# A change to a kernel

A Trainium2 kernel in Tile. Each change is traced through the code before it is run; then its result is given, and at the end why.

## The inputs

From the reference program:

~~~python
D_MODEL = 2048
BATCH = 1
SEQ = 256
DEPTH = 2
MIX_WIDTH = D_MODEL
N_MLSTM_HEADS = 4
MLSTM_HEAD_DIM = MIX_WIDTH // 2 // N_MLSTM_HEADS
MLSTM_WIDTH = N_MLSTM_HEADS * MLSTM_HEAD_DIM
N_RET_HEADS = 4
RET_HEAD_DIM = MIX_WIDTH // 2 // N_RET_HEADS
RET_WIDTH = N_RET_HEADS * RET_HEAD_DIM
CONV_WIDTH = 4
GATE_SOFTCAP = 15.0
CHUNK = 128
ROPE_BASE = 10000.0
EVEN_IN_WIDTH = 4 * MLSTM_WIDTH + 2 * N_MLSTM_HEADS + 4 * RET_WIDTH
N_ATTN_HEADS = 16
ATTN_HEAD_DIM = MIX_WIDTH // N_ATTN_HEADS
N_IDX_HEADS = 16
IDX_HEAD_DIM = 64
MAX_TOPK = 256
Q_BLOCK = 128
ODD_IN_WIDTH = (N_ATTN_HEADS * ATTN_HEAD_DIM + 2 * ATTN_HEAD_DIM
                + N_IDX_HEADS * IDX_HEAD_DIM + IDX_HEAD_DIM + N_IDX_HEADS)
REL_BUCKETS = 32
REL_MAX_DISTANCE = 128
D_FF = 4 * D_MODEL
N_EVEN = (DEPTH + 1) // 2
N_ODD = DEPTH // 2
EPS = 1e-6
kernel_name = "hybrid_mlstm_retention_dsa_trunk"
_drawn_inputs = setup_inputs
def setup_inputs(seed: int = 0) -> dict:
    key = jax.random.key(seed)
    ks = jax.random.split(key, 20)
    f32 = jnp.float32
    nrm = lambda k, shp: jax.random.normal(k, shp, f32)
    gate_b = jnp.concatenate([
        0.1 * nrm(ks[10], (N_EVEN, N_MLSTM_HEADS)),
        jnp.linspace(3.0, 6.0, N_MLSTM_HEADS, dtype=f32)[None, :] + 0.1 * nrm(ks[11], (N_EVEN, N_MLSTM_HEADS)),
    ], axis=-1)
    return {
        "x": nrm(ks[0], (BATCH, SEQ, D_MODEL)),
        "c": nrm(ks[1], (BATCH, D_MODEL)),
        "ada_w": nrm(ks[2], (DEPTH, D_MODEL, 6 * D_MODEL)) * D_MODEL ** -0.5,
        "ada_b": 0.01 * nrm(ks[3], (DEPTH, 6 * D_MODEL)),
        "norm1_g": 1.0 + 0.02 * nrm(ks[4], (DEPTH, D_MODEL)),
        "norm2_g": 1.0 + 0.02 * nrm(ks[5], (DEPTH, D_MODEL)),
        "mlp_w1": nrm(ks[6], (DEPTH, D_MODEL, D_FF)) * D_MODEL ** -0.5,
        "mlp_w2": nrm(ks[7], (DEPTH, D_FF, D_MODEL)) * D_FF ** -0.5,
        "even_w_in": nrm(ks[8], (N_EVEN, D_MODEL, EVEN_IN_WIDTH)) * D_MODEL ** -0.5,
        "even_conv_w": nrm(ks[9], (N_EVEN, CONV_WIDTH, 2 * MLSTM_WIDTH)) * CONV_WIDTH ** -0.5,
        "even_gate_b": gate_b,
        "even_head_norm_g": 1.0 + 0.02 * nrm(ks[12], (N_EVEN, N_MLSTM_HEADS + N_RET_HEADS, MLSTM_HEAD_DIM)),
        "even_w_out": nrm(ks[13], (N_EVEN, MIX_WIDTH, D_MODEL)) * MIX_WIDTH ** -0.5,
        "odd_w_in": nrm(ks[14], (N_ODD, D_MODEL, ODD_IN_WIDTH)) * D_MODEL ** -0.5,
        "odd_q_norm_g": 1.0 + 0.02 * nrm(ks[15], (N_ODD, ATTN_HEAD_DIM)),
        "odd_k_norm_g": 1.0 + 0.02 * nrm(ks[16], (N_ODD, ATTN_HEAD_DIM)),
        "odd_w_out": nrm(ks[17], (N_ODD, MIX_WIDTH, D_MODEL)) * MIX_WIDTH ** -0.5,
        "rel_bias": 0.5 * nrm(ks[18], (REL_BUCKETS, N_ATTN_HEADS)),
    }
def setup_inputs(seed=0):
    import zlib
    import numpy as np
    out = dict(_drawn_inputs(seed))
    spreads = {}
    factors = {'norm1_g': 3.724,
     'even_head_norm_g': 6.058,
     'odd_q_norm_g': 8.0,
     'odd_k_norm_g': 8.0,
     'rel_bias': 4.139}
    for name, (base, spread) in spreads.items():
        noise = np.random.default_rng([zlib.crc32(name.encode()), seed]).standard_normal(out[name].shape)
        drawn = base * np.exp(spread * noise) if base else spread * noise
        out[name] = __import__('jax').numpy.asarray(drawn.astype(out[name].dtype))
    for name, factor in factors.items():
        out[name] = (out[name] * factor).astype(out[name].dtype)
    return out
~~~

## The kernel

This version passes the check below. Parts that the changes do not touch are left out, as marked.

~~~python
import math
from contextlib import ExitStack
import numpy as np
import concourse.bass as bass
import concourse.tile as tile
from concourse import mybir
from concourse._compat import with_exitstack
F32 = mybir.dt.float32
F32R = mybir.dt.float32r
I32 = mybir.dt.int32
AF = mybir.ActivationFunctionType
OP = mybir.AluOpType
AX = mybir.AxisListType
PSUM = bass.MemoryType.PSUM
DRAM = bass.MemoryType.DRAM
P = 128
T = 256
D = 2048
KT = D // P
DFF = 8192
EPS = 1e-6
NEG = -3.0e38
TAKEN = -3.4e38
# ... lines 24 to 28 left out
def _cuts(d):
    out, o = {}, 0
    for n, w in d.items():
        out[n] = (o, w)
        o += w
    return out, o
# ... lines 35 to 38 left out
    cneg = np.where(j[None, :] >= p[:, None], 0.0, -1.0e30)
    tri = np.where(p[None, :] >= p[:, None], 1.0, 0.0)
# ... lines 41 to 68 left out
def bcast(ap, n):
    a = [list(s) for s in ap.ap]
    return bass.AP(tensor=ap.tensor, offset=ap.offset, ap=[a[0], [0, n]] + a[1:])
def back(ap):
    a = [list(s) for s in ap.ap]
    return bass.AP(tensor=ap.tensor, offset=ap.offset + a[1][1] - 1, ap=[a[0], [-1, a[1][1]]])
@with_exitstack
def tile_trunk(ctx: ExitStack, tc: tile.TileContext, io, out):
    nc = tc.nc
    V, S, G, PE, SP = nc.vector, nc.scalar, nc.gpsimd, nc.tensor, nc.sync
    keep = ctx.enter_context(tc.tile_pool(name="keep", bufs=1))
    hsp = ctx.enter_context(tc.tile_pool(name="hsp", bufs=18))
    wp = ctx.enter_context(tc.tile_pool(name="wp", bufs=3))
    tmp = ctx.enter_context(tc.tile_pool(name="tmp", bufs=3))
    small = ctx.enter_context(tc.tile_pool(name="small", bufs=4))
    lin = ctx.enter_context(tc.tile_pool(name="lin", bufs=4, space=PSUM))
    mix = ctx.enter_context(tc.tile_pool(name="mix", bufs=1, space=PSUM))
    dram = ctx.enter_context(tc.tile_pool(name="dram", bufs=1, space=DRAM))
    free = [0, 1, 2, 3]
    def bank(which=None):
        if which is None:
            which = free.pop(0)
            free.append(which)
        return mix.tile([P, 512], F32, tag=f"M{which}", name=f"M{which}")
    def lbank():
        return lin.tile([P, 512], F32, tag="L", name="L")
    def sums(n):
        return [lbank() if i < 4 else bank(i - 4) for i in range(n)]
    def mm(o, a, b, start=True, stop=True):
        PE.matmul(o, a, b, start=start, stop=stop, skip_group_check=True)
    c0o, c0w = _cuts(_C0)
    c0 = keep.tile([P, c0w], F32, name="c0")
    SP.dma_start(c0, io["c0"])
    ident, ones = c0[:, 0:128], c0[:, 128:256]
    one1 = c0[:, 128:129]
    epsc = keep.tile([P, 1], F32, name="epsc")
    V.memset(epsc, EPS)
    adab = io["ada_b"].rearrange("l (r p) -> l r p", p=P)
    prm = keep.tile([P, 384], F32, name="prm")
    x = io["x"][0]
    xT = keep.tile([P, KT, T], F32, name="xT")
    mod = [keep.tile([P, 96], F32, name=f"mod{l}") for l in range(2)]
    acol = keep.tile([P, 2, 2, KT], F32, name="acol")
    cond = keep.tile([P, KT], F32, name="cond")
# ... lines 113 to 122 left out
    def load_rows(i):
        r = tmp.tile([P, P], F32, tag="rows", bufs=1, name="rows")
        o = 0
        for ap, n in rows_of[i]:
            SP.dma_start(r[o:o + n, :], ap)
            o += n
        return r, o
    def put_rows(i, r, n):
        b = bank()
        PE.transpose(b[:, 0:n], r[0:n, :], ident[0:n, 0:n])
        V.tensor_copy(prm[:, i * 128:i * 128 + n], b[:, 0:n])
    bada = [prm[:, 0:96], prm[:, 128:224]]
    hng = prm[:, 112:128]
    ngain = {(0, 0): prm[:, 224:240], (0, 1): prm[:, 240:256],
             (1, 0): prm[:, 256:272], (1, 1): prm[:, 272:288]}
    convw = prm[:, 288:352]
    qng, kng = prm[:, 352:353], prm[:, 353:354]
    def newton(y, v, a):
        V.tensor_tensor(a, y, y, op=OP.mult)
        V.scalar_tensor_tensor(a, a, -0.5, v, op0=OP.mult, op1=OP.mult)
        V.scalar_tensor_tensor(y, a, 1.5, y, op0=OP.add, op1=OP.mult)
    def rsqrt(y, v, n):
        a = small.tile([P, 16], F32, tag="rs_a", name="rs_a")[:, :n]
        V.tensor_scalar(y.bitcast(I32), v.bitcast(I32), 1, None, op0=OP.logical_shift_right)
        V.tensor_scalar(y.bitcast(I32), y.bitcast(I32), -1, 0x5F3759DF, op0=OP.mult, op1=OP.add)
        for _ in range(3):
            newton(y, v, a)
    def st(n, tag):
        return small.tile([P, 16], F32, tag=tag, name=tag)[:, :n]
    def spread(cols, which=None):
        dg = tmp.tile([P, T], F32, tag="diag", bufs=2, name="diag")
        for t in range(2):
            V.tensor_scalar(dg[:, t * P:(t + 1) * P], ident, cols[:, t:t + 1], None, op0=OP.mult)
        b = bank(which)
        mm(b[:, 0:T], ones, dg)
        return b[:, 0:T]
    def hs_tile():
        return hsp.tile([P, 2 * T], F32R, tag="hs", name="hs")
    def split_to_hs(src):
        h = hs_tile()
        S.copy(h[:, 0:T], src)
        V.tensor_tensor(h[:, T:2 * T], src, h[:, 0:T].bitcast(F32), op=OP.subtract)
        return h
    def wsplit(raw, n):
        wh = wp.tile([P, 1024], F32R, tag="wh", name="wh")
        wl = wp.tile([P, 1024], F32R, tag="wl", name="wl")
        S.copy(wh[:, :n], raw[:, :n])
        V.tensor_tensor(wl[:, :n], raw[:, :n], wh[:, :n].bitcast(F32), op=OP.subtract)
        return wh, wl
    def wload(W, k0, kper, cols):
        w = sum(c1 - c0_ for c0_, c1 in cols)
        raw = wp.tile([P, 1024], F32, tag="raw", bufs=4, name="raw")
        rv = raw[:, :kper * w].rearrange("p (k c) -> p k c", k=kper)
        o = 0
        for a, b in cols:
            SP.dma_start(rv[:, :, o:o + b - a],
                         W[k0 * P:(k0 + kper) * P, a:b].rearrange("(k p) c -> p k c", p=P))
            o += b - a
        return wsplit(raw, kper * w)
    def tmul(o, h, wh, wl, c, m, start, stop):
        mm(o[0:m, 0:2 * T], wh[:, c:c + m], h[:, 0:2 * T], start=start, stop=False)
        mm(o[0:m, 0:T], wl[:, c:c + m], h[:, 0:T], start=False, stop=stop)
    def linear(W, nk, kper, cols, hget, plan, evac, banks, stag=1, fill=None):
        w = sum(b - a for a, b in cols)
        bs = [None] * len(plan)
        batch = []
        steps = list(range(0, nk, kper))
        for i, k0 in enumerate(steps):
# ... lines 191 to 207 left out
            batch = []
    def nmul2(q):
        qs = slice(q * T, (q + 1) * T)
        def f(o, h, wh, wl, c, m, start, stop):
            mm(o[0:m, qs], wh[:, c:c + m], h[:, 0:T], start=start, stop=False)
            mm(o[0:m, qs], wh[:, c:c + m], h[:, T:2 * T], start=False, stop=False)
            mm(o[0:m, qs], wl[:, c:c + m], h[:, 0:T], start=False, stop=stop)
        return f
    PAIRS = [[(0, P), (P, P)], [(2 * P, P), (3 * P, P)]]
    def linear_n(W, nk, kper, c0_, hget, evac, fill=None):
        bs = [lbank() for _ in range(2)]
        for k0 in range(0, nk, kper):
            wh, wl = wload(W, k0, kper, [(c0_, c0_ + 512)])
            if fill is not None:
                fill()
            for t in range(2):
                for kk in range(kper):
                    k = k0 + kk
                    nmul(bs[t], hget(k), t, wh[:, kk * 512:(kk + 1) * 512], wl[:, kk * 512:(kk + 1) * 512],
                         k == 0, k == nk - 1)
        for t in range(2):
            evac(t, bs[t])
    def nmul(o, h, t, wh, wl, start, stop):
        hi = h[:, t * P:(t + 1) * P]
        lo = h[:, T + t * P:T + (t + 1) * P]
        mm(o, hi, wh, start=start, stop=False)
        mm(o, hi, wl, start=False, stop=False)
        mm(o, lo, wh, start=False, stop=stop)
    def put_sum(dst, b, m=P):
        t = tmp.tile([P, T], F32, tag="half", name="half")
        S.copy(t[0:m], b[0:m, T:2 * T])
        V.tensor_tensor(dst, b[0:m, 0:T], t[0:m], op=OP.add)
    def row_sums(dst, tiles, func=AF.Copy):
        b = bank()
        for i, t in enumerate(tiles):
            PE.transpose(b[:, i * P:(i + 1) * P], t, ident)
        for i in range(len(tiles)):
            j = tmp.tile([P, P], F32, tag="junk", bufs=2, name="junk")
            S.activation(j, b[:, i * P:(i + 1) * P], func, accum_out=dst[:, i:i + 1])
    def ada_cols(l, acc, c):
        cs = st(KT, "adac")
        for q in range(4):
            row_sums(cs[:, 4 * q:4 * q + 4], [acc[:, j * P:(j + 1) * P] for j in range(4 * q, 4 * q + 4)])
        V.tensor_tensor(mod[l][:, c * KT:(c + 1) * KT], cs, bada[l][:, c * KT:(c + 1) * KT], op=OP.add)
        if c in (1, 4):
            n = c // 3
            V.scalar_tensor_tensor(acol[:, l, n, :], mod[l][:, c * KT:(c + 1) * KT], 1.0, ngain[l, n],
                                   op0=OP.add, op1=OP.mult)
    def ada_steps(chunks):
        for l, c in chunks:
            acc = wp.tile([P, D], F32, tag="acc", bufs=1, name="acc")
            for kr in range(KT):
                for hf in range(2):
                    r = wp.tile([P, 1024], F32, tag="ada", bufs=2, name="ada")
# ... lines 262 to 271 left out
    class Fill:
        def __init__(self, chunks, slots):
            self.g = ada_steps(chunks)
            self.n = 32 * len(chunks)
            self.rate = self.n / max(1, slots - 2)
            self.due = 0.0
            self.done = 0
        def __call__(self):
            self.due += self.rate
            while self.done < min(self.n, int(self.due)):
                next(self.g)
                self.done += 1
        def flush(self):
            for _ in self.g:
                pass
    def shift(l, c):
        return mod[l][:, c * KT:(c + 1) * KT]
    class Norm:
        def __init__(self):
            self.acc = tmp.tile([P, T], F32, tag="ssq", bufs=1, name="ssq")
            self.n = 0
            self.last = None
        def add(self, k):
            s = tmp.tile([P, T], F32, tag="sq", bufs=2, name="sq")
            S.activation(s, xT[:, k, :], AF.Square)
            if self.n == 0:
                w = st(1, "warm")
                S.activation(w, epsc, AF.Sqrt)
                V.tensor_copy(self.acc, s)
            elif self.n < KT - 1:
                V.tensor_tensor(self.acc, self.acc, s, op=OP.add)
            else:
                self.last = s
            self.n += 1
        def finish(self, l, n):
            b = bank()
            mm(b[:, 0:T], ones, self.acc, start=True, stop=False)
            mm(b[:, 0:T], ones, self.last, start=False, stop=True)
            y, v, a = (tmp.tile([P, T], F32, tag=f"nm{i}", bufs=1, name="nm") for i in range(3))
            S.activation(y, b[:, 0:T], AF.Sqrt, scale=1.0 / D, bias=epsc)
            V.tensor_scalar(v, b[:, 0:T], 1.0 / D, EPS, op0=OP.mult, op1=OP.add)
            V.reciprocal(y, y)
            newton(y, v, a)
            rb = y
            sh = shift(l, 3 * n)
            hs = []
            for k in range(KT):
                t = tmp.tile([P, T], F32, tag="half", name="half")
                V.scalar_tensor_tensor(t, xT[:, k, :], acol[:, l, n, k:k + 1], rb, op0=OP.mult, op1=OP.mult)
                h = hs_tile()
                S.activation(h[:, 0:T], t, AF.Identity, bias=sh[:, k:k + 1])
                V.scalar_tensor_tensor(h[:, T:2 * T], t, sh[:, k:k + 1], h[:, 0:T].bitcast(F32),
                                       op0=OP.add, op1=OP.subtract)
                hs.append(h)
            return hs
    def residual(W, nk, hget, gate, norm, groups, stag, fill):
        k0 = 0
        for plan, banks in groups:
            n = sum(len(tl) for tl in plan)
            first = [k0 + sum(len(tl) for tl in plan[:j]) for j in range(len(plan))]
            def evac(j, b, plan=plan, first=first):
                for q in range(2):
                    k = first[j] + (q if len(plan[j]) == 2 else 0)
                    V.scalar_tensor_tensor(xT[:, k, :], b[:, q * T:(q + 1) * T], gate[:, k:k + 1], xT[:, k, :],
                                           op0=OP.mult, op1=OP.add)
                    if norm is not None and (q == 1 or len(plan[j]) == 2):
                        norm.add(k)
            linear(W, nk, 1, [(k0 * P, (k0 + n) * P)], hget, plan, evac, banks, stag=stag, fill=fill)
            k0 += n
    def out_groups():
        plan = [[(2 * j * P, P), ((2 * j + 1) * P, P)] for j in range(4)]
        return [(plan, lambda j: lbank())] * 2
    def mlp_groups():
        plan = [[(6 * P, P), (7 * P, P)]] + [[(j * P, P)] for j in range(6)]
        plan = plan[1:] + plan[:1]
        return [(plan, lambda j: lbank() if j < 4 else bank(j - 4))] * 2
    def mlp(l, hs, fill1, fill2, norm):
        with ExitStack() as es:
            zp = es.enter_context(tc.tile_pool(name=f"z{l}", bufs=1))
            z = [None] * (DFF // P)
            rot_ = [0]
            def banks1(j):
                rot_[0] += 1
                i = rot_[0] % 7
                return lbank() if i < 4 else bank(i - 4)
            free[:] = [3]
            for g in range(DFF // 512):
                def evac(j, b, g=g):
                    a = tmp.tile([P, T], F32, tag="half", name="half")
                    put_sum(a, b)
                    zt = zp.tile([P, T], F32, tag=f"z{4 * g + j}", name="z")
                    V.scalar_tensor_tensor(zt, a, 0.0, a, op0=OP.max, op1=OP.mult)
                    z[4 * g + j] = zt
# ... lines 365 to 373 left out
    wE = io["even_w_in"][0]
    v_of = {}
    hs = [None] * KT
    mixs = ExitStack()
    vp = mixs.enter_context(tc.tile_pool(name="vp", bufs=3))
    def vtile():
        v = vp.tile([P, 2, 2, 260], F32, tag="v", name="v")
        G.memset(v[:, :, :, 256:257], 1.0)
        return v
    def put_v(v, t, b):
        S.copy(v[:, t, :, 0:256], b.rearrange("p (h c) -> p h c", h=2))
    with ExitStack() as es:
        sp0 = es.enter_context(tc.tile_pool(name="start", bufs=1))
        r0, n0 = load_rows(0)
        xn = sp0.tile([P, 2, D], F32, tag="ar", bufs=3, name="xn")
        for t in range(2):
            SP.dma_start(xn[:, t, :], x[t * P:(t + 1) * P, :])
        put_rows(0, r0, n0)
        e = st(KT, "ce")
        S.activation(e, prm[:, 96:112], AF.Exp, scale=-1.0)
        V.tensor_scalar(e, e, 1.0, None, op0=OP.add)
        V.reciprocal(e, e)
        V.tensor_tensor(cond, e, prm[:, 96:112], op=OP.mult)
        for i in (1, 2):
            r, n = load_rows(i)
            put_rows(i, r, n)
        ss, v, r = st(2, "nv"), st(2, "nw"), st(2, "nr")
        junk = sp0.tile([P, 2, D], F32, tag="ar", bufs=3, name="junk")
        for t in range(2):
# ... lines 403 to 405 left out
        for k in range(0, KT, 2):
            b = bank()
            for i in range(4):
                PE.transpose(b[:, i * P:(i + 1) * P],
                             xn[:, i % 2, (k + i // 2) * P:(k + i // 2 + 1) * P], ident)
            S.copy(xT[:, k:k + 2, :].rearrange("p k t -> p (k t)"), b)
        rb = spread(r)
        rbs = sp0.tile([P, T], F32, name="rbs")
        V.tensor_copy(rbs, rb)
        nb = sums(6)
        nb = [nb[2 * i:2 * i + 2] for i in range(3)]
        q0b = bank(2)
        free[:] = [3]
        wcols = [(2048, 3072), (6152, 6664), (0, 256)]
        for pr in range(KT // 2):
            acc = sp0.tile([P, 2, T], F32, tag="acc0", bufs=2, name="acc0")
            for kh in range(2):
                ar = sp0.tile([P, 8, 2, T], F32, tag="ar", bufs=3, name="ar")
                for c in range(2):
                    SP.dma_start(ar[:, :, c, :],
                                 io["ada_w"][0, kh * 1024:(kh + 1) * 1024, c * D + pr * T:c * D + (pr + 1) * T]
                                 .rearrange("(k p) c -> p k c", p=P))
                for kr in range(8):
                    cc = cond[:, kh * 8 + kr:kh * 8 + kr + 1]
                    if kh == 0 and kr == 0:
                        V.tensor_scalar(acc, ar[:, kr], cc, None, op0=OP.mult)
                    else:
                        V.scalar_tensor_tensor(acc, ar[:, kr], cc, acc, op0=OP.mult, op1=OP.add)
            ws = {}
            for k in (2 * pr, 2 * pr + 1):
                ws[k] = [wp.tile([P, 1024], F32, tag="raw", bufs=4, name="raw") for _ in range(2)]
                for i, o, (a, b) in zip((0, 1, 1), (0, 0, 512), wcols):
                    SP.dma_start(ws[k][i][:, o:o + b - a], wE[k * P:(k + 1) * P, a:b])
            cs = st(4, "adac")
            row_sums(cs, [acc[:, i // 2, (i % 2) * P:(i % 2 + 1) * P] for i in range(4)])
            mview = mod[0][:, 0:32].rearrange("p (c k) -> p c k", c=2)[:, :, 2 * pr:2 * pr + 2]
            V.tensor_tensor(mview, cs.rearrange("p (c k) -> p c k", c=2),
                            bada[0][:, 0:32].rearrange("p (c k) -> p c k", c=2)[:, :, 2 * pr:2 * pr + 2], op=OP.add)
            V.scalar_tensor_tensor(acol[:, 0, 0, 2 * pr:2 * pr + 2], mod[0][:, 16 + 2 * pr:18 + 2 * pr], 1.0,
                                   ngain[0, 0][:, 2 * pr:2 * pr + 2], op0=OP.add, op1=OP.mult)
            for k in (2 * pr, 2 * pr + 1):
                hf = sp0.tile([P, T], F32, tag="hf", bufs=3, name="hf")
                V.scalar_tensor_tensor(hf, xT[:, k, :], acol[:, 0, 0, k:k + 1], rbs, op0=OP.mult, op1=OP.mult)
                S.activation(hf, hf, AF.Identity, bias=shift(0, 0)[:, k:k + 1])
                w = ws[k]
                for s in range(3):
                    for t in range(2):
                        mm(nb[s][t], hf[:, t * P:(t + 1) * P], w[s // 2][:, s % 2 * 512:s % 2 * 512 + 512], k == 0, k == KT - 1)
                for e in range(2):
                    mm(q0b[:, e * T:(e + 1) * T], w[1][:, 512 + e * P:512 + (e + 1) * P], hf,
                       k == 0 and e == 0, k == KT - 1)
                hs[k] = split_to_hs(hf)
        for s in range(3):
            v_of[s] = vtile()
            for t in range(2):
                put_v(v_of[s], t, nb[s][t])
    free[:] = [0, 1, 3]
    mp = mixs.enter_context(tc.tile_pool(name="mp", bufs=1))
    c1o, c1w = _cuts(_C1)
    c1 = mp.tile([P, c1w], F32, name="c1")
    SP.dma_start(c1, io["c1"])
    cneg, tri = c1[:, 0:256], c1[:, 256:384]
    selr = c1[0:4, 384:896]
    c2o, c2w = _cuts(_C2)
    c2 = mp.tile([P, c2w], F32, name="c2")
    SP.dma_start(c2, io["c2"])
    cos, sin = c2[:, 0:256], c2[:, 256:512]
    gb = small.tile([8, 1], F32, tag="gb", bufs=1, name="gb")
    SP.dma_start(gb, io["even_gate_b"].rearrange("o g -> g o"))
    V.tensor_scalar(gb, gb, 1.0 / 15.0, None, op0=OP.mult)
    wg = tmp.tile([P, KT, 8], F32, tag="diag", bufs=2, name="wg")
    SP.dma_start(wg, wE[:, 4096:4104].rearrange("(k p) c -> p k c", p=P))
    wgh, wgl = wsplit(wg.rearrange("p k c -> p (k c)"), KT * 8)
    gbk = lbank()
    for k in range(KT):
        tmul(gbk, hs[k], wgh, wgl, k * 8, 8, k == 0, k == KT - 1)
    gl = mp.tile([8, 2, T], F32, tag="hraw", bufs=2, name="gl")
    gr, ls = gl[:, 0, :], gl[:, 1, :]
    put_sum(gr, gbk, 8)
    S.activation(gr, gr, AF.Tanh, bias=gb, scale=1.0 / 15.0)
    V.tensor_scalar(gr, gr, 15.0, None, op0=OP.mult)
    S.activation(ls, gr, AF.Exp, scale=-1.0)
    S.activation(ls, ls, AF.Ln, bias=1.0)
    gc = mp.tile([P, 2, 16], F32, name="gc")
    b = bank()
    for t in range(2):
        PE.transpose(b[:, t * 16:t * 16 + 8], gr[:, t * P:(t + 1) * P], ident[0:8, 0:8])
        PE.transpose(b[:, t * 16 + 8:t * 16 + 16], ls[:, t * P:(t + 1) * P], ident[0:8, 0:8])
    V.tensor_copy(gc.rearrange("p a b -> p (a b)"), b[:, 0:32])
    lfc = mp.tile([P, 2, 4], F32, name="lfc")
    V.tensor_scalar(lfc, gc[:, :, 12:16], -1.0, None, op0=OP.mult)
    b = bank()
    mm(b[:, 0:4], tri, lfc[:, 0, :])
    mm(b[:, 4:8], ones, lfc[:, 0, :], start=True, stop=False)
    mm(b[:, 4:8], tri, lfc[:, 1, :], start=False, stop=True)
    bc = mp.tile([P, 2, 4], F32, name="bc")
    V.tensor_copy(bc.rearrange("p a b -> p (a b)"), b[:, 0:8])
    ac = mp.tile([P, 2, 4], F32, name="ac")
    V.tensor_tensor(ac, gc[:, :, 0:4], bc, op=OP.subtract)
    b = bank()
    for t in range(2):
        PE.transpose(b[0:4, t * P:(t + 1) * P], ac[:, t, :], ident)
    mt = mp.tile([4, 2, T], F32, tag="hraw", bufs=2, name="mt")
    m0, m1 = mt[:, 0, :], mt[:, 1, :]
    V.tensor_scalar(m0, b[0:4, 0:T], 0.0, None, op0=OP.max)
    d = 1
    while d < T:
        V.tensor_copy(m1[:, 0:d], m0[:, 0:d])
        V.tensor_tensor(m1[:, d:], m0[:, d:], m0[:, :T - d], op=OP.max)
        m0, m1 = m1, m0
        d *= 2
    b = bank()
    for t in range(2):
        PE.transpose(b[:, t * 4:t * 4 + 4], m0[:, t * P:(t + 1) * P], ident[0:4, 0:4])
    expm = mp.tile([P, 2, 4], F32, name="expm")
    V.tensor_tensor(expm.rearrange("p a b -> p (a b)"), b[:, 0:8], bc.rearrange("p a b -> p (a b)"), op=OP.add)
    S.activation(expm, expm, AF.Exp, scale=-1.0)
    emat = []
    for h in range(4):
        b = bank()
        mm(b[:, 0:T], selr[:, h * P:(h + 1) * P], m0)
        E = mp.tile([P, 384], F32, tag=f"E{h}", name="E")
        V.tensor_tensor(E[:, 0:T], cneg, b[:, 0:T], op=OP.subtract)
        V.tensor_tensor(E[:, T:], cneg[:, 0:P], b[:, P:T], op=OP.subtract)
        S.activation(E[:, 0:T], E[:, 0:T], AF.Exp, bias=ac[:, 0, h:h + 1])
        S.activation(E[:, T:], E[:, T:], AF.Exp, bias=ac[:, 1, h:h + 1])
        emat.append(E)
    y = [None] * KT
    def mix_head(hd, qt, kt, v, gate, weight, ml):
        b = bank()
        for dd in range(2):
            mm(b[:, 0:T], kt[:, dd, 0:P], qt[:, dd, :], start=dd == 0, stop=dd == 1)
        for dd in range(2):
            mm(b[:, T:T + P], kt[:, dd, P:T], qt[:, dd, P:T], start=dd == 0, stop=dd == 1)
        pt = mp.tile([P, 384], F32, tag="pt", bufs=2, name="pt")
        if ml is not None:
            V.scalar_tensor_tensor(pt, b[:, 0:384], 1.0 / 16.0, weight, op0=OP.mult, op1=OP.mult)
        else:
            V.tensor_tensor(pt, b[:, 0:384], weight, op=OP.mult)
        n = 257 if ml is not None else 256
        if ml is not None:
            nb_ = [bank(), bank()]
        else:
            both = bank()
            nb_ = [both[:, 0:T], both[:, T:2 * T]]
        mm(nb_[0][:, 0:n], pt[:, 0:P], v(0)[:, 0:n])
        mm(nb_[1][:, 0:n], pt[:, P:T], v(0)[:, 0:n], start=True, stop=False)
        mm(nb_[1][:, 0:n], pt[:, T:], v(1)[:, 0:n], start=False, stop=True)
        ms, vv, f = st(2, "hm"), st(2, "hv"), st(2, "hf")
        yn = mp.tile([P, 2, T], F32, tag="yn", bufs=2, name="yn")
        for t in range(2):
            S.activation(yn[:, t, :], nb_[t][:, 0:T], AF.Square, accum_out=ms[:, t:t + 1])
        if ml is not None:
            de, dn = st(2, "hd"), st(2, "hn")
            for t in range(2):
                V.tensor_copy(dn[:, t:t + 1], nb_[t][:, T:T + 1])
            V.scalar_tensor_tensor(de, dn, -1.0, dn, op0=OP.mult, op1=OP.max)
            V.tensor_tensor(de, de, expm[:, :, ml], op=OP.max)
            V.reciprocal(de, de)
            V.scalar_tensor_tensor(vv, de, 1.0 / 256.0, de, op0=OP.mult, op1=OP.mult)
            V.tensor_tensor(vv, vv, ms, op=OP.mult)
            V.tensor_scalar(vv, vv, EPS, None, op0=OP.add)
            rsqrt(f, vv, 2)
            V.tensor_tensor(f, f, de, op=OP.mult)
        else:
            V.tensor_scalar(vv, ms, 1.0 / 256.0, EPS, op0=OP.mult, op1=OP.add)
            rsqrt(f, vv, 2)
        for t in range(2):
            S.activation(yn[:, t, :], nb_[t][:, 0:T], AF.Copy, scale=f[:, t:t + 1])
        tb = bank()
        for e in range(2):
            for t in range(2):
                PE.transpose(tb[:, e * T + t * P:e * T + (t + 1) * P], yn[:, t, e * P:(e + 1) * P], ident)
        yt = mp.tile([P, 2, T], F32, tag=f"y{hd}", name="y")
        for e in range(2):
            V.scalar_tensor_tensor(yt[:, e, :], gate[:, e, :], hng[:, 2 * hd + e:2 * hd + e + 1],
                                   tb[:, e * T:(e + 1) * T], op0=OP.mult, op1=OP.mult)
            y[2 * hd + e] = yt[:, e, :]
    def hget(k):
        return hs[k]
    fill = Fill([(0, 2), (0, 3), (0, 4)], 108)
    parts = {}
    def have(hd, what, t):
        d = parts.setdefault(hd, {})
        d[what] = t
        if len(d) == 3:
            if hd < 4:
                v, weight, ml = v_of[hd // 2], emat[hd], hd
            else:
                v, weight, ml = v_of[hd // 2], rmask[hd - 4], None
            mix_head(hd, d["q"], d["k"], lambda t: v[:, t, hd % 2, :], d["g"], weight, ml)
    def two(b):
        return b.rearrange("p (e t) -> p e t", e=2)
    def take_o(hd):
        def f(b):
            g = mp.tile([P, 2, T], F32, tag="gate", bufs=3, name="gate")
            S.activation(g, two(b), AF.Sigmoid)
            have(hd, "g", g)
        return f
    def take_g(hd):
        def f(b):
            g = mp.tile([P, 2, T], F32, tag="gate", bufs=3, name="gate")
            S.activation(g, two(b), AF.Sigmoid)
            V.tensor_tensor(g, g, two(b), op=OP.mult)
            have(hd, "g", g)
        return f
    def conv(hd, what):
        base = 2 * hd + (8 if what == "k" else 0)
        def f(b):
            t = mp.tile([P, 2, T], F32, tag="hraw", bufs=2, name="hraw")
            c = mp.tile([P, 2, T], F32, tag="cv", bufs=3, name="cv")
            S.copy(t, two(b))
            for e in range(2):
                w = [convw[:, j * 16 + base + e:j * 16 + base + e + 1] for j in range(4)]
                S.activation(c[:, e, :], b[:, e * T:(e + 1) * T], AF.Copy, scale=w[3])
                for s in range(1, 4):
                    V.scalar_tensor_tensor(c[:, e, s:], t[:, e, :T - s], w[3 - s], c[:, e, s:],
                                           op0=OP.mult, op1=OP.add)
            g = mp.tile([P, 2, T], F32, tag="qk", bufs=5, name="qk")
            S.activation(g, c, AF.Sigmoid)
            V.tensor_tensor(g, g, c, op=OP.mult)
            have(hd, what, g)
        return f
    def rot(hd, what):
        def f(b):
            a = mp.tile([P, 2, T], F32, tag="cv", bufs=3, name="cv")
            t = mp.tile([P, 2, T], F32, tag="hraw", bufs=2, name="hraw")
            V.tensor_tensor(a, two(b), bcast(sin, 2), op=OP.mult)
            V.tensor_tensor(t, two(b), bcast(cos, 2), op=OP.mult)
            g = mp.tile([P, 2, T], F32, tag="qk", bufs=5, name="qk")
            V.tensor_tensor(g[:, 0, :], t[:, 0, :], a[:, 1, :], op=OP.subtract)
            V.tensor_tensor(g[:, 1, :], t[:, 1, :], a[:, 0, :], op=OP.add)
            have(hd, what, g)
        return f
    def segment(*units):
        n = len(units)
        linear(wE, KT, 4 // n, [(c, c + 256) for c, _ in units], hget, PAIRS[:n],
               lambda j, b: units[j][1](b), lambda j: lbank(), fill=fill)
    def u(what, hd):
        if hd < 4:
            c = {"q": 0, "k": 1024, "g": 3072}[what] + 256 * hd
            return (c, take_o(hd) if what == "g" else conv(hd, what))
        c = {"q": 4104, "k": 5128, "g": 7176}[what] + 256 * (hd - 4)
        return (c, take_g(hd) if what == "g" else rot(hd, what))
    conv(0, "q")(q0b)
    free[:] = [0, 1, 2, 3]
    segment(u("k", 0), u("g", 0))
    segment(u("q", 1), u("k", 1))
    segment(u("g", 1), u("q", 2))
    segment(u("k", 2), u("g", 2))
    segment(u("q", 3), u("k", 3))
    segment(u("g", 3), u("g", 4))
    v_of[3] = vtile()
    linear_n(wE, KT, 2, 6664, hget, lambda t, b: put_v(v_of[3], t, b), fill=fill)
    rmask = []
    for h in range(4):
        m = mp.tile([P, 384], F32, tag=f"E{h}", name="rmask")
        SP.dma_start(m, io["c4"][:, h * 384:(h + 1) * 384])
        rmask.append(m)
    segment(u("q", 4), u("k", 4))
    segment(u("g", 5), u("q", 5))
    segment(u("k", 5), u("g", 6))
    segment(u("q", 6), u("k", 6))
    segment(u("g", 7), u("q", 7))
    segment(u("k", 7))
    ys = {}
    def yget(k):
        if k not in ys:
            ys[k] = split_to_hs(y[k])
        return ys[k]
    nrm = Norm()
    residual(io["even_w_out"][0], KT, yget, shift(0, 2), nrm, out_groups(), 3, fill)
    fill.flush()
    mixs.close()
    hs = nrm.finish(0, 1)
    nrm = Norm()
    mlp(0, hs, Fill([(0, 5), (1, 0), (1, 1)], 128), Fill([(1, 2), (1, 3), (1, 4)], 128), nrm)
    hs = nrm.finish(1, 0)
    wO = io["odd_w_in"][0]
    with ExitStack() as es:
        ap = es.enter_context(tc.tile_pool(name="ap", bufs=1))
        c3 = ap.tile([P, 640], F32, name="c3")
        SP.dma_start(c3, io["c3"])
        cq = c3[:, 0:256]
        rb_ = ap.tile([32, 16], F32, name="relb")
        SP.dma_start(rb_, io["rel_bias"])
        b = bank()
        mm(b[0:16, 0:384], rb_, c3[0:32, 256:640])
        bv = ap.tile([16, 384], F32, name="bv")
        V.tensor_copy(bv, b[0:16, 0:384])
        bd = dram.tile([16, 384], F32, name="bd")
        SP.dma_start(bd, bv)
        bias = ap.tile([P, 16, T], F32, name="bias")
        SP.dma_start(bias, bass.AP(tensor=bd[:, :].tensor, offset=bd[:, :].offset,
                                   ap=[[1, P], [384, 16], [1, T]]))
        kT = ap.tile([P, T], F32, name="kT")
        vT = ap.tile([P, T], F32, name="vT")
        ik = ap.tile([P, T], F32, name="ik")
        iwT = ap.tile([16, T], F32, name="iwT")
        vN = ap.tile([P, 2, P], F32, name="vN")
        iw = ap.tile([P, 2, 16], F32, name="iw")
# ... lines 707 to 732 left out
        sc1 = ap.tile([P, T], F32, name="sc1")
        sc0 = ap.tile([P, P], F32, name="sc0")
        def evac_iq(base):
            def f(j, b):
                iq2 = ap.tile([P, 2, T], F32, tag="iq", bufs=2, name="iq")
                S.copy(iq2.rearrange("p e t -> p (e t)"), b)
                for e in range(2):
                    index_pair(iq2[:, e, :], base + 2 * j + e)
            return f
        def index_pair(iq, n):
# ... lines 743 to 747 left out
            for hh in range(2):
                r = ap.tile([P, 384], F32, tag="ri", bufs=2, name="ri")
# ... lines 750 to 760 left out
        m8 = ap.tile([P, 8], F32, name="m8")
        nsel = ap.tile([P, 384], F32, name="nsel")
# ... lines 763 to 771 left out
        def attend(hd, qt, rq):
# ... lines 773 to 775 left out
            lg = ap.tile([P, 384], F32, tag="lg", bufs=2, name="lg")
# ... lines 777 to 793 left out
            pt = ap.tile([P, 384], F32, tag="pt", bufs=2, name="pt")
# ... lines 795 to 798 left out
            o = ap.tile([P, T], F32, tag=f"o{hd}", name="o")
            V.tensor_copy(o, ob[:, 0:T])
            oT[hd] = o
        for s in range(4):
            def evac_q(j, b, s=s):
                qt = ap.tile([P, 2, T], F32, tag="qt", bufs=4, name="qt")
                S.copy(qt.rearrange("p e t -> p (e t)"), b)
                v, f, ms = st(4, "hv"), st(4, "hf"), st(4, "hm")
                row_sums(ms, [qt[:, i // 2, (i % 2) * P:(i % 2 + 1) * P] for i in range(4)], AF.Square)
                V.tensor_scalar(v, ms, 1.0 / 128.0, EPS, op0=OP.mult, op1=OP.add)
                rsqrt(f, v, 4)
                V.tensor_scalar(f, f, 128.0 ** -0.5, None, op0=OP.mult)
                for e in range(2):
                    attend(4 * s + 2 * j + e, qt[:, e, :], f[:, 2 * e:2 * e + 2])
            linear(wO, KT, 2, [(512 * s, 512 * s + 512)], hget_, PAIRS, evac_q, lambda j: lbank())
        os_ = {}
        def oget(k):
            if k not in os_:
                os_[k] = split_to_hs(oT[k])
            return os_[k]
        nrm = Norm()
        residual(io["odd_w_out"][0], KT, oget, shift(1, 2), nrm, out_groups(), 3, None)
    hs = nrm.finish(1, 1)
    mlp(1, hs, Fill([(1, 5)], 100), None, None)
    with ExitStack() as es:
        op_ = es.enter_context(tc.tile_pool(name="op", bufs=4))
        for c in range(4):
            for t in range(2):
                b = lin.tile([P, 512], F32, tag="L", name="L")
                for i in range(4):
                    PE.transpose(b[:, i * P:(i + 1) * P], xT[:, 4 * c + i, t * P:(t + 1) * P], ident)
                o = op_.tile([P, 512], F32, name="o")
                (S.copy if t else V.tensor_copy)(o, b)
                SP.dma_start(out[0, t * P:(t + 1) * P, c * 512:(c + 1) * 512], o)
_INS = ['x', 'c', 'ada_w', 'ada_b', 'norm1_g', 'norm2_g', 'mlp_w1', 'mlp_w2', 'even_w_in', 'even_conv_w',
        'even_gate_b', 'even_head_norm_g', 'even_w_out', 'odd_w_in', 'odd_q_norm_g', 'odd_k_norm_g',
        'odd_w_out', 'rel_bias']
_OUTS = [((1, 256, 2048), 'float32')]
def kernel(**inputs):
# ... lines 838 to 843 left out
    for name in _INS:
        a = np.ascontiguousarray(inputs[name])
        arrays[f"in_{name}_dram"] = a
        args[name] = nc.dram_tensor(f"in_{name}_dram", a.shape, _mybir.dt.from_np(a.dtype),
                                    kind="ExternalInput").ap()
    for name, a in shape_constants().items():
        arrays[f"const_{name}_dram"] = a
        args[name] = nc.dram_tensor(f"const_{name}_dram", a.shape, _mybir.dt.from_np(a.dtype),
                                    kind="ExternalInput").ap()
    shape, dtype = _OUTS[0]
    out = nc.dram_tensor("out_0_dram", shape, _mybir.dt.from_np(np.dtype(dtype)), kind="ExternalOutput").ap()
# ... lines 855 to 859 left out
~~~

## The check

Each version is built for the chip and then run in the instruction-level simulator with its race detector on. The run must end, and the outputs must be finite and agree with the reference within bounds. A version can fail by a data race, a semaphore race, a deadlock, NaN or inf, wrong values, a read of memory that it has not written, or a refusal by the build. The simulator fills memory that was never written with NaN and refuses most reads of bytes that still belong to an earlier tile. Tile gives a tile its slot at its first write; tiles of one tag take their slots in the order in which the code first writes them, while other ready work may be reordered; a deadlock over slots is found when the kernel is built. The race detector takes semaphore waits and drains, with what follows from them, as order. Queue order serves between TensorE's matmuls and transposes, except in the row-tile case below; on another engine it does not order a compute instruction's write after an earlier compute instruction's read, whatever the distance. It also counts as data races, when nothing orders them, two engines on one PSUM bank and 32-partition quadrant, reads included; two matmuls from different row tiles of one tiling mode into one bank and quadrant; and two Pool instructions in which different Q7 cores both read or both write the same 16 partitions, the cores being counted from each operand's start partition. A wait on an engine's compute instruction covers its earlier compute instructions. Most reads of SBUF or PSUM bytes last written under another tensor's name are refused, padding included.

## Change 1, to the kernel above

~~~diff
--- before.py
+++ after.py
@@ -307,7 +307,8 @@
             b = bank()
             mm(b[:, 0:T], ones, self.acc, start=True, stop=False)
             mm(b[:, 0:T], ones, self.last, start=False, stop=True)
-            y, v, a = (tmp.tile([P, T], F32, tag=f"nm{i}", bufs=1, name="nm") for i in range(3))
+            y = tmp.tile([P, T], F32, tag="nm", bufs=1, name="nm")
+            v, a = (tmp.tile([P, T], F32, tag="sq", bufs=2, name="sq") for _ in range(2))
             S.activation(y, b[:, 0:T], AF.Sqrt, scale=1.0 / D, bias=epsc)
             V.tensor_scalar(v, b[:, 0:T], 1.0 / D, EPS, op0=OP.mult, op1=OP.add)
             V.reciprocal(y, y)
@@ -412,12 +413,8 @@
         rb = spread(r)
         rbs = sp0.tile([P, T], F32, name="rbs")
         V.tensor_copy(rbs, rb)
-        nb = sums(6)
-        nb = [nb[2 * i:2 * i + 2] for i in range(3)]
-        q0b = bank(2)
         free[:] = [3]
-        wcols = [(2048, 3072), (6152, 6664), (0, 256)]
-        for pr in range(KT // 2):
+        def cond_pair(pr):
             acc = sp0.tile([P, 2, T], F32, tag="acc0", bufs=2, name="acc0")
             for kh in range(2):
                 ar = sp0.tile([P, 8, 2, T], F32, tag="ar", bufs=3, name="ar")
@@ -431,35 +428,59 @@
                         V.tensor_scalar(acc, ar[:, kr], cc, None, op0=OP.mult)
                     else:
                         V.scalar_tensor_tensor(acc, ar[:, kr], cc, acc, op0=OP.mult, op1=OP.add)
+            cs = st(4, "adac")
+            row_sums(cs, [acc[:, i // 2, (i % 2) * P:(i % 2 + 1) * P] for i in range(4)])
+            two_k = slice(2 * pr, 2 * pr + 2)
+            mview = mod[0][:, 0:32].rearrange("p (c k) -> p c k", c=2)[:, :, two_k]
+            V.tensor_tensor(mview, cs.rearrange("p (c k) -> p c k", c=2),
+                            bada[0][:, 0:32].rearrange("p (c k) -> p c k", c=2)[:, :, two_k], op=OP.add)
+            V.scalar_tensor_tensor(acol[:, 0, 0, two_k], mod[0][:, 16 + 2 * pr:18 + 2 * pr], 1.0,
+                                   ngain[0, 0][:, two_k], op0=OP.add, op1=OP.mult)
+            out = {}
+            for k in (2 * pr, 2 * pr + 1):
+                hf = sp0.tile([P, T], F32, tag="hf", bufs=3, name="hf")
+                V.scalar_tensor_tensor(hf, xT[:, k, :], acol[:, 0, 0, k:k + 1], rbs, op0=OP.mult, op1=OP.mult)
+                S.activation(hf, hf, AF.Identity, bias=shift(0, 0)[:, k:k + 1])
+                hs[k] = split_to_hs(hf)
+                out[k] = hf
+            return out
+        HALF = KT // 2
+        for s in range(3):
+            v_of[s] = vtile()
+        q0 = vp.tile([P, 2 * T], F32, tag="q0", bufs=1, name="q0")
+        wcols = [(2048, 3072), (6152, 6664), (0, 256)]
+        nb = sums(6)
+        nb = [nb[2 * i:2 * i + 2] for i in range(3)]
+        q0b = bank(2)
+        for pr in range(HALF // 2):
             ws = {}
+            hfs = cond_pair(pr)
             for k in (2 * pr, 2 * pr + 1):
                 ws[k] = [wp.tile([P, 1024], F32, tag="raw", bufs=4, name="raw") for _ in range(2)]
                 for i, o, (a, b) in zip((0, 1, 1), (0, 0, 512), wcols):
                     SP.dma_start(ws[k][i][:, o:o + b - a], wE[k * P:(k + 1) * P, a:b])
-            cs = st(4, "adac")
-            row_sums(cs, [acc[:, i // 2, (i % 2) * P:(i % 2 + 1) * P] for i in range(4)])
-            mview = mod[0][:, 0:32].rearrange("p (c k) -> p c k", c=2)[:, :, 2 * pr:2 * pr + 2]
-            V.tensor_tensor(mview, cs.rearrange("p (c k) -> p c k", c=2),
-                            bada[0][:, 0:32].rearrange("p (c k) -> p c k", c=2)[:, :, 2 * pr:2 * pr + 2], op=OP.add)
-            V.scalar_tensor_tensor(acol[:, 0, 0, 2 * pr:2 * pr + 2], mod[0][:, 16 + 2 * pr:18 + 2 * pr], 1.0,
-                                   ngain[0, 0][:, 2 * pr:2 * pr + 2], op0=OP.add, op1=OP.mult)
             for k in (2 * pr, 2 * pr + 1):
-                hf = sp0.tile([P, T], F32, tag="hf", bufs=3, name="hf")
-                V.scalar_tensor_tensor(hf, xT[:, k, :], acol[:, 0, 0, k:k + 1], rbs, op0=OP.mult, op1=OP.mult)
-                S.activation(hf, hf, AF.Identity, bias=shift(0, 0)[:, k:k + 1])
-                w = ws[k]
+                w, hf = ws[k], hfs[k]
                 for s in range(3):
                     for t in range(2):
-                        mm(nb[s][t], hf[:, t * P:(t + 1) * P], w[s // 2][:, s % 2 * 512:s % 2 * 512 + 512], k == 0, k == KT - 1)
+                        mm(nb[s][t], hf[:, t * P:(t + 1) * P], w[s // 2][:, s % 2 * 512:s % 2 * 512 + 512],
+                           k == 0, k == HALF - 1)
                 for e in range(2):
                     mm(q0b[:, e * T:(e + 1) * T], w[1][:, 512 + e * P:512 + (e + 1) * P], hf,
-                       k == 0 and e == 0, k == KT - 1)
-                hs[k] = split_to_hs(hf)
+                       k == 0 and e == 0, k == HALF - 1)
         for s in range(3):
-            v_of[s] = vtile()
             for t in range(2):
                 put_v(v_of[s], t, nb[s][t])
-    free[:] = [0, 1, 3]
+        S.copy(q0, q0b)
+        qk = sums(7)
+        for k in range(KT):
+            for i in range(2):
+                wh, wl = wload(wE, k, 1, [(256 + 896 * i, 1152 + 896 * i)])
+                for j in range(7):
+                    g = 7 * i + j
+                    nmul2(g % 2)(qk[g // 2], hs[k], wh, wl, j * P, P, k == 0 and g % 2 == 0, k == KT - 1)
+            if k % 2 == 1 and k < HALF:
+                cond_pair((HALF + k - 1) // 2)
     mp = mixs.enter_context(tc.tile_pool(name="mp", bufs=1))
     c1o, c1w = _cuts(_C1)
     c1 = mp.tile([P, c1w], F32, name="c1")
@@ -613,7 +634,7 @@
         base = 2 * hd + (8 if what == "k" else 0)
         def f(b):
             t = mp.tile([P, 2, T], F32, tag="hraw", bufs=2, name="hraw")
-            c = mp.tile([P, 2, T], F32, tag="cv", bufs=3, name="cv")
+            c = mp.tile([P, 2, T], F32, tag="cv", bufs=2, name="cv")
             S.copy(t, two(b))
             for e in range(2):
                 w = [convw[:, j * 16 + base + e:j * 16 + base + e + 1] for j in range(4)]
@@ -621,18 +642,18 @@
                 for s in range(1, 4):
                     V.scalar_tensor_tensor(c[:, e, s:], t[:, e, :T - s], w[3 - s], c[:, e, s:],
                                            op0=OP.mult, op1=OP.add)
-            g = mp.tile([P, 2, T], F32, tag="qk", bufs=5, name="qk")
+            g = mp.tile([P, 2, T], F32, tag="qk", bufs=9, name="qk")
             S.activation(g, c, AF.Sigmoid)
             V.tensor_tensor(g, g, c, op=OP.mult)
             have(hd, what, g)
         return f
     def rot(hd, what):
         def f(b):
-            a = mp.tile([P, 2, T], F32, tag="cv", bufs=3, name="cv")
+            a = mp.tile([P, 2, T], F32, tag="cv", bufs=2, name="cv")
             t = mp.tile([P, 2, T], F32, tag="hraw", bufs=2, name="hraw")
             V.tensor_tensor(a, two(b), bcast(sin, 2), op=OP.mult)
             V.tensor_tensor(t, two(b), bcast(cos, 2), op=OP.mult)
-            g = mp.tile([P, 2, T], F32, tag="qk", bufs=5, name="qk")
+            g = mp.tile([P, 2, T], F32, tag="qk", bufs=9, name="qk")
             V.tensor_tensor(g[:, 0, :], t[:, 0, :], a[:, 1, :], op=OP.subtract)
             V.tensor_tensor(g[:, 1, :], t[:, 1, :], a[:, 0, :], op=OP.add)
             have(hd, what, g)
@@ -647,14 +668,30 @@
             return (c, take_o(hd) if what == "g" else conv(hd, what))
         c = {"q": 4104, "k": 5128, "g": 7176}[what] + 256 * (hd - 4)
         return (c, take_g(hd) if what == "g" else rot(hd, what))
-    conv(0, "q")(q0b)
+    for j in range(7):
+        conv(*((j + 1, "q") if j < 3 else (j - 3, "k")))(qk[j])
+    free[:] = [3]
+    nb = sums(6)
+    nb = [nb[2 * i:2 * i + 2] for i in range(3)]
+    q0b = bank(2)
+    for k in range(HALF, KT):
+        w = [wload(wE, k, 1, wcols[:1]), wload(wE, k, 1, wcols[1:])]
+        fill()
+        for s in range(3):
+            for t in range(2):
+                wh, wl = (x_[:, s % 2 * 512:s % 2 * 512 + 512] for x_ in w[s // 2])
+                nmul(nb[s][t], hs[k], t, wh, wl, k == HALF, k == KT - 1)
+        for e in range(2):
+            nmul2(e)(q0b, hs[k], *w[1], 512 + e * P, P, k == HALF and e == 0, k == KT - 1)
+    for s in range(3):
+        for t in range(2):
+            va = v_of[s][:, t, :, 0:256]
+            V.tensor_tensor(va, va, nb[s][t].rearrange("p (h c) -> p h c", h=2), op=OP.add)
+    V.tensor_tensor(q0, q0, q0b, op=OP.add)
+    conv(0, "q")(q0)
     free[:] = [0, 1, 2, 3]
-    segment(u("k", 0), u("g", 0))
-    segment(u("q", 1), u("k", 1))
-    segment(u("g", 1), u("q", 2))
-    segment(u("k", 2), u("g", 2))
-    segment(u("q", 3), u("k", 3))
-    segment(u("g", 3), u("g", 4))
+    segment(u("g", 0), u("g", 1))
+    segment(u("g", 2), u("g", 3))
     v_of[3] = vtile()
     linear_n(wE, KT, 2, 6664, hget, lambda t, b: put_v(v_of[3], t, b), fill=fill)
     rmask = []
@@ -662,12 +699,12 @@
         m = mp.tile([P, 384], F32, tag=f"E{h}", name="rmask")
         SP.dma_start(m, io["c4"][:, h * 384:(h + 1) * 384])
         rmask.append(m)
-    segment(u("q", 4), u("k", 4))
-    segment(u("g", 5), u("q", 5))
-    segment(u("k", 5), u("g", 6))
-    segment(u("q", 6), u("k", 6))
-    segment(u("g", 7), u("q", 7))
-    segment(u("k", 7))
+    segment(u("g", 4), u("q", 4))
+    segment(u("k", 4), u("g", 5))
+    segment(u("q", 5), u("k", 5))
+    segment(u("g", 6), u("q", 6))
+    segment(u("k", 6), u("g", 7))
+    segment(u("q", 7), u("k", 7))
     ys = {}
     def yget(k):
         if k not in ys:
~~~

### Trace

1. The diff, in order.
 - `finish`: `y` goes to tag `nm` (1 slot); `v` and `a` go to tag `sq` (2 slots), both in `tmp`.
 - Start block: the per-pair work becomes `cond_pair(pr)`, using `acc0`, `ar`, `hf`, `adac` and `bank()`.
 - `vtile()` moves ahead of the loop; new `q0` in `vp`, [P, 512] F32, 1 slot.
 - The `nb`/`q0b` loop covers k 0 to 7 only; results go to `v_of` and `q0`.
 - New `qk = sums(7)` with a k loop over 16 and `wload` of 896 columns; `cond_pair` is called inside it.
 - `free[:] = [0, 1, 3]` is removed.
 - `conv`/`rot`: `cv` goes 3 to 2 slots, `qk` 5 to 9.
 - Seven `conv` calls on `qk[j]`, then a second `sums(6)` loop for k 8 to 15, adds into `v_of` and `q0`, and `conv(0, "q")(q0)`.
 - Segments are reordered and reduced.

2. `finish`: do `v` and `a` collide with the last `sq` tile? `self.last` is one of the two `sq` slots, read by `mm(b[:, 0:T], ones, self.last, ...)`. That matmul precedes the first write of `v`, and the write of `a` comes later in `newton`. Each waits for its slot's release, and the matmul needs neither. Closed.

3. First loop, pr = 0: `cond_pair(0)` writes `hs[0]`, `hs[1]` and returns two `hf` tiles. Matmuls with k = 0 carry start, k = 7 carries stop. At pr = 3, k = 6 and 7. The `q0b` start is only at k = 0, e = 0; e = 1 finds the bank's bits cleared and overwrites, as the Trainium skill's PSUM page states for a later group at disjoint columns. `hf` has 3 slots; pair pr + 1 takes two more after the pair's matmuls are traced. No wait points forward. `q0` is written whole by `S.copy(q0, q0b)` from a bank whose 512 columns were all written.

4. Second loop, columns. i = 0 loads 256 to 1152, i = 1 loads 1152 to 2048; 896 fits the 1024-wide raw tile. g = 7i + j holds column 256 + 128g. g = 0, 1 land in `qk[0]` (head 1 q); g = 4, 5 in `qk[2]` (head 3 q); g = 6, 7 in `qk[3]` (column 1024, head 0 k), g = 12, 13 in `qk[6]` (head 3 k). The later `conv(*((j + 1, "q") if j < 3 else (j - 3, "k")))` names the same heads. Start is on even g only, and the even half precedes the odd half in each bank. Values hold.

5. Is `hs[8]` to `hs[15]` written before use? After k = 1, `cond_pair(4)`; k = 3, 5, 7 give pairs 5, 6, 7. At k = 8, `hs[8]` exists, and all 16 exist after k = 7, with 18 slots of tag `hs`. The returned `hf` tiles are unused but are read by `split_to_hs`. Closed.

6. PSUM slots. `sums(7)` is four `lbank()` plus M0, M1, M2. With `free` at [3], `cond_pair` takes M3 only. The four L slots go from `nb` to `qk[0]` to `qk[3]` once `put_v` has read them. So at the end of the start block all four L slots and M0 to M2 are occupied by `qk`. Who reads `qk[j]`? Only `conv(...)(qk[j])`, after `def u`, far below.

7. What lies between? Hunk line numbers move by +21 both after the start-block hunk and at the next one (613 to 634), so the code between stands unchanged. It holds `gbk = lbank()` and `tmul(gbk, hs[k], wgh, wgl, ...)`. Tag `L` has `bufs=4`. In first-write order this is the tile after `qk[0..3]`, so the first `tmul` needs one of those four to be released.

8. Could the scheduler run one of the convs ahead to release it, since the conv does not use gate data? `conv` begins `t = mp.tile([P, 2, T], F32, tag="hraw", bufs=2, ...)` and reads the bank by `S.copy(t, two(b))`. Tag `hraw` has 2 slots. Earlier in code order come `gl = mp.tile([8, 2, T], F32, tag="hraw", bufs=2, ...)` and `mt` with the same tag. Tiles of one tag are first written in code order, so conv's `t` comes third, behind `gl` and `mt`, and needs `gl` released.

9. `gl` is first written by `put_sum(gr, gbk, 8)`, which reads `gbk`. The loop is then: `gbk`'s first matmul waits for an L slot; every L slot waits for an `S.copy(t, two(b))` of j = 0 to 3; each such copy waits for `hraw` behind `gl`; `gl` waits for `gbk`. Even if the other reader of the bank, `S.activation(c..., b...)`, ran early, the release needs all accessors. The same holds for `qk[1]`, `qk[2]` and `qk[3]`. In the code before the change, `put_v` released the L banks before `gbk`, and only M2 stayed held. No order escapes this cycle.

10. M banks in between: with `free` at [3], each `b = bank()` reuses M3. Every one is read before the next is first written (`gc`, `bc`, `m0`, `expm`, the four `E`), so M3 alone adds no cycle.

11. Space, which a build could refuse first. Bytes per partition in the mixing phase: keep 20064 (with `c0` at its 256 visible columns; its table is left out), hsp 36864, wp 57344, tmp 10752, small 3872, vp 12480 + 2048, mp 68352 (`qk` 18432, `y` 16384, `gate` 6144, `E` 6144, `cv` and `hraw` and `yn` 4096 each, `c1` 3584, `pt` 3072, `c2` 2048, the rest 256). Sum 211776, against about 208 KiB by the Trainium skill's SBUF page. It fits by about 1 KiB. The start pool (`ar` 49152, `acc0` 4096, `hf` 3072, `rbs` 1024) stays lower, as mp is not yet open.

12. Remaining places. Tag `qk` with 9 slots: seven convs plus `conv(0, "q")` make 8 live before `u("g", 0)`. The second `sums(6)` follows the convs in code. `nmul` there starts at k = 8 and stops at k = 15; `q0` and `v_of` are added on VectorE with one PSUM input each. `conv` reads `q0` from SBUF legally. None of these fails before step 9.

13. Weighing: values, columns and space hold; the tight space sum is the only rival. The cycle between tag `L` and tag `hraw` exists on every schedule, so the forecast is that building stops with a slot deadlock at `gbk`.

Verdict before the run: it deadlocks (chance of passing: 3 in 100).

### Result

The version deadlocked.

~~~text
DeadlockException: Deadlock detected!
Tile v_2931 (needed by I-2932, InstMemset from kernel.py::382) is waiting for a slot of tag 'v' (without tag= or offset=, a tile's tag is its name) of pool 'vp' (bufs=3); all of that tag's slots are held by v_199, v_201, v_203.
Tile L_1620 (needed by I-1621, InstMatmult from kernel.py::98) is waiting for a slot of tag 'L' (without tag= or offset=, a tile's tag is its name) of pool 'lin' (bufs=4); all of that tag's slots are held by L_528, L_529, L_530, L_531.
Tile wh_1877 (needed by I-1879, InstTensorCopy from kernel.py::169) is waiting for a slot of tag 'wh' (without tag= or offset=, a tile's tag is its name) of pool 'wp' (bufs=3); all of that tag's slots are held by wh_1616, wh_1840, wh_1847.
Tile M0_1835 (needed by I-1863, InstMatmult from kernel.py::98) is waiting for a slot of tag 'M0' (without tag= or offset=, a tile's tag is its name) of pool 'mix' (bufs=1); all of that tag's slots are held by M0_532.
Tile M1_1836 (needed by I-1866, InstMatmult from kernel.py::98) is waiting for a slot of tag 'M1' (without tag= or offset=, a tile's tag is its name) of pool 'mix' (bufs=1); all of that tag's slots are held by M1_533.
Tile M2_1837 (needed by I-1869, InstMatmult from kernel.py::98) is waiting for a slot of tag 'M2' (without tag= or offset=, a tile's tag is its name) of pool 'mix' (bufs=1); all of that tag's slots are held by M2_534.
Tile raw_1956 (needed by I-1957, InstDMACopy from kernel.py::178) is waiting for a slot of tag 'raw' (without tag= or offset=, a tile's tag is its name) of pool 'wp' (bufs=4); all of that tag's slots are held by raw_1875, raw_1881, raw_1916, raw_1922.
Tile ada_3378 (needed by I-3379, InstDMACopy from kernel.py::263) is waiting for a slot of tag 'ada' (without tag= or offset=, a tile's tag is its name) of pool 'wp' (bufs=2); all of that tag's slots are held by ada_3310, ada_3344.
[cut]
~~~

## Trying a fix

Steps 6 to 9 found it: L_1620 is `gbk`, and L_528 to L_531 are `qk[0]` to `qk[3]`. The other complete lines, up to the cut, are downstream. `gbk` needs a bank outside `L`; idle M3, from `bank()` with `free` at [3], supplies it.

~~~diff
--- before.py
+++ after.py
@@ -498,5 +498,5 @@
     SP.dma_start(wg, wE[:, 4096:4104].rearrange("(k p) c -> p k c", p=P))
     wgh, wgl = wsplit(wg.rearrange("p k c -> p (k c)"), KT * 8)
-    gbk = lbank()
+    gbk = bank()
     for k in range(KT):
         tmul(gbk, hs[k], wgh, wgl, k * 8, 8, k == 0, k == KT - 1)
~~~

`gbk` takes M3 after the last `row_sums` releases it, and `put_sum` frees it for the gate transposes. `gl` and `mt` then release `hraw`, so the convs run and free L and M0 to M2. Heads 0 and 1 later free a `v` slot. The tile is the same [P, 512], so no space is added. A hidden value or race fault in the late accumulation, or the tight SBUF total, remains the risk; neither shows in the recount. Chance of passing: 86 in 100.

The patched version passed the check.

The pass confirms that one changed line breaks the ring, and shows the predicted value, race and space risks absent under the check; the patched version was not run on a chip. The patch cures the fault and keeps the whole change. It gives up little: `gbk` now shares M3 with the `row_sums` banks and the gate block's later banks. That `gbk` "needs a bank outside `L`" is too strong: it holds while `gl` and `mt` come ahead of the convs' tiles in the first-write order of tag `hraw`. Another tag for these two tiles, one that the convs do not use, would open the ring as well, since the convs could then be scheduled ahead of `gbk` and release `L`; this was not run.

## Why change 1 failed

A tile waits until a slot of its tag is released, and tiles of one tag are first written in code order. Both rules come from the check's description. The `hraw` half of the ring is not in the printed part of the message; it follows from the second rule. Before the change `put_v` had read the L banks ahead of `gbk`, so they could be released.

On a chip. The build stops while the instructions are being ordered, so no program exists and nothing reaches a chip.

The trace in hindsight. The forecast was right. Steps 6 to 9 decided it, and they hold: the message confirms the L half by tile name, and the pass after a change to `gbk`'s bank alone bears out the ring.

The space sum in step 11 recounts to 211776 bytes of about 208 KiB, with `c0` counted only at its visible columns. The patched version keeps the same SBUF tags and slot counts, so its pass settles that doubt. It also bears out, as far as the check tests them, the column mapping, `hs` timing, `sq` reuse and split accumulation of steps 2 to 5 and 12, since those lines are unchanged there. Whether moving the gate block after the convs, with `lbank()` kept, would pass was not run.

To carry over. When a change leaves live tiles in every slot of a tag across a block of code, look for a tile of that tag inside the block. Then check whether the late readers that would free the slots must themselves wait for the block, through data or through the slots of another tag that the block takes first.
